# A change to a kernel

A Trainium2 kernel in raw Bass. Each change is traced through the code before it is run; then its result is given, and at the end why.

## The inputs

From the reference program:

~~~python
D_MODEL = 1024
BATCH = 1
SEQ = 1024
DEPTH = 1
DEC_BATCH = 8
DEC_SEQ = 1
PAST_LEN = 8192
PAGE_SIZE = 128
MIX_WIDTH = D_MODEL
LRU_WIDTH = (3 * MIX_WIDTH) // 8
LRU_HEADS = 6
LRU_HEAD_DIM = LRU_WIDTH // LRU_HEADS
CONV_WIDTH = 4
LRU_C = 8.0
MLSTM_WIDTH = (3 * MIX_WIDTH) // 8
MLSTM_HEADS = 4
MLSTM_HEAD_DIM = MLSTM_WIDTH // MLSTM_HEADS
MLSTM_CHUNK = 128
POOL_WIDTH = MIX_WIDTH - LRU_WIDTH - MLSTM_WIDTH
POOL_WINDOWS = (2, 4, 8, 16)
POOL_GROUPS = 4
POOL_GROUP_DIM = POOL_WIDTH // POOL_GROUPS
POOL_BUF = 15
D_FF = 4 * D_MODEL
EPS = 1e-6
IN_COLS = 2 * LRU_WIDTH + 4 * MLSTM_WIDTH + 2 * MLSTM_HEADS + POOL_WIDTH
kernel_name = "hybrid_rglru_mlstm_pool_decode_step"
~~~

The reference program's inputs, by name, type and shape:

~~~text
x_prompt: float32 [1, 1024, 1024]
x_sample: float32 [8, 1, 1024]
state_lru_h: float32 [1, 8, 384]
state_lru_conv: float32 [1, 8, 3, 384]
state_mlstm_C: float32 [1, 8, 4, 96, 96]
state_mlstm_n: float32 [1, 8, 4, 96]
state_mlstm_m: float32 [1, 8, 4]
state_pool: float32 [1, 8, 15, 256]
c_prompt: float32 [1, 1024]
c_sample: float32 [8, 1024]
norm1_g: float32 [1, 1024]
norm2_g: float32 [1, 1024]
w_ada: float32 [1, 1024, 6144]
b_ada: float32 [1, 6144]
w_in: float32 [1, 1024, 2568]
conv_w: float32 [1, 4, 384]
conv_b: float32 [1, 384]
lru_wa: float32 [1, 6, 64, 64]
lru_ba: float32 [1, 6, 64]
lru_wx: float32 [1, 6, 64, 64]
lru_bx: float32 [1, 6, 64]
lru_lam: float32 [1, 384]
mlstm_bi: float32 [1, 4]
mlstm_bf: float32 [1, 4]
mlstm_norm_g: float32 [1, 4, 96]
pool_w: float32 [1, 4, 64, 64]
pool_scale: float32 [1, 4, 64]
w_out: float32 [1, 1024, 1024]
w_ff1: float32 [1, 1024, 4096]
w_ff2: float32 [1, 4096, 1024]
final_g: float32 [1024]
~~~

## The kernel

This version passes the check below. Parts that the changes do not touch are left out, as marked.

~~~python
from contextlib import ExitStack
import numpy as np
import concourse.bass as bass
from concourse import mybir
ALU = mybir.AluOpType
ACT = mybir.ActivationFunctionType
AX_X = mybir.AxisListType.X
F32 = mybir.dt.float32
F32R = mybir.dt.float32r
P = 128
D = 1024
SEQ = 1024
DEC = 8
TOK = SEQ + DEC
CH = TOK // 3
NCH = 3
LAST = CH - DEC
KT = D // P
LRU_T = 3
ML_T = 3
POOL_T = 2
# ... lines 22 to 25 left out
HALVES = ((0, 64), (64, 128))
PBUF = 15
# ... lines 28 to 32 left out
FF_BLOCKS = 4
NADA = 6 * KT
ADA_FIRST = 2 * KT
N_MIX = 2 * LRU_T + 3 * ML_T + POOL_T
N_KQO = LRU_T + 3 * ML_T
N_OUT = KT
N_FF = FF_BLOCKS * 2 * KT
N_UNITS = N_MIX + N_OUT + N_FF
RAW = 4
# ... lines 42 to 45 left out
for _n, _w in (("g1", KT), ("g2", KT), ("gf", KT), ("b_ada", NADA), ("conv_w", LRU_T * CONV), ("conv_b", LRU_T),
               ("ba", LRU_T), ("bx", LRU_T), ("lam", LRU_T), ("pool_scale", POOL_T), ("inv_win", POOL_T),
               ("ml_g", ML_T), ("fix", POOL_T * PBUF), ("h0", LRU_T * DEC)):
# ... lines 49 to 51 left out
def plan_mix():
    ada = [("ADA", j) for j in range(ADA_FIRST, NADA)]
    first = [(("ADA", k), ("ADA", KT + k), ("N", 0, k)) for k in range(KT)]
    p = []
    before = {2: [("SQ", 0)], 3: [("WV",)], 4: [("NS", 0)] + [f[2] for f in first[:KT // 2]], 6: [("SQ", 1)]}
    for k, steps in enumerate(first):
        p += before.get(k, []) + list(steps if k >= KT // 2 else steps[:2])
    p += [("NS", 1)] + [("N", 1, k) for k in range(KT)] + [("W0",), ("SQ", 2), ("V", 0), ("V", 1), ("V", 2), ("NS", 2)]
    p += [("N", 2, k) for k in range(KT + 1)] + [("V", t) for t in range(3, NLC + 1)]
    def unit(u, between):
        for c in range(NCH):
            p.append(("D", u, c))
            p.extend(between.get(3 * u + c, []))
# ... lines 65 to 84 stand in the diff
    assert not ada
    return p
UNIT_KIND = [("xr", t) for t in range(3)] + [("k", t) for t in range(3)] + [("q", t) for t in range(3)] + \
            [("o", t) for t in range(3)] + [("u", t) for t in range(2)] + [("gr", t) for t in range(3)]
AUX = ["X0", "X1", "X2", "X3", "X4"]
def bank_uses(plan):
    count = {b: 0 for b in AUX}
    use = {}
    def add(key, bank):
        use[key] = (bank, count[bank])
        count[bank] += 1
    for s in plan:
        k = s[0]
        if k == "NS":
            add(s, "X0")
# ... lines 100 to 111 stand in the diff
                    add((*s, g, c), ("X0", "X1", "X2")[c])
        elif k == "S":
            add(("S", s[1]), "X0")
            add(("KT", s[1]), "X3")
        elif k == "AB":
            add(("A", s[1]), "X1")
            add(("B", s[1]), "X2")
        elif k == "U":
            add(s, "X0")
        elif k == "POOL":
            for c in range(NCH):
# ... lines 123 to 129 stand in the diff
        self.sem, self.base, self.off = sem, 0, 0
    @property
    def at(self):
        return self.base + self.off
    def enter(self, i, per):
        self.before, self.per = self.at, per
        self.base, self.off = self.before + i * per, 0
    def leave(self, times):
        assert self.off == self.per, (self.off, self.per)
        self.base, self.off = self.before + times * self.per, 0
def norm_target(c, kt):
    return ("HS", 0, SEQ, DEC) if kt == KT else ("H", kt, c * CH, LAST if c == NCH - 1 else CH)
# ... lines 142 to 155 left out
def build(nc, I, O):
    plan = plan_mix()
    use = bank_uses(plan)
# ... lines 159 to 161 left out
    P_MIX = len(pieces)
    P_NORM = NCH * KT + 1
    P_FF = P_MIX + P_NORM
# ... lines 165 to 174 left out
    PER = NCH * RAW
    N_SQ = NCH * KT
    U_FF = N_MIX + N_OUT
    U_LAST = U_FF + (FF_BLOCKS - 1) * 2 * KT
    U_MID, P_MID = U_FF + 2 * KT, P_FF + NCH * KT
    P_LAST = P_FF + (FF_BLOCKS - 1) * NCH * KT
    N_LD_S = 1 + 4 + 2 * (4 + 1) + 1
    with ExitStack() as ctx:
        SLOT = TOK * 4
# ... lines 184 to 188 left out
        def at(name, shape, off, dt=F32):
            return nc.alloc_sbuf_tensor_at(name, shape, dt, offset=off)
# ... lines 191 to 193 left out
        H_hi = new("H_hi", [P, KT, TOK], F32R)
        H_lo = new("H_lo", [P, KT, TOK], F32R)
        rY = region(2 * KT * SLOT)
        Y_hi = at("Y_hi", [P, KT, TOK], rY, F32R)
        Y_lo = at("Y_lo", [P, KT, TOK], rY + KT * SLOT, F32R)
# ... lines 199 to 202 left out
        X = at("X", [P, KT, TOK], rX)
        slot = [rY + k * SLOT for k in range(2 * KT)]
        X0T = at("X0T", [P, KT, TOK], rY)
        WV_hi = at("WV_hi", [P, KT, VCOLS], slot[8], F32R)
        XR = [at(f"XR{t}", [P, SEQ + CONV - 1], slot[3 + t]) for t in range(3)]
        XC, RG = at("XC", [P, TOK], slot[6]), at("RG", [P, TOK], slot[7])
# ... lines 209 to 215 stand in the diff
        WV_lo = at("WV_lo", [P, KT, VCOLS], rX + KT * VCOLS * 4, F32R)
        VS = [at(f"VS{b}", [P, HEADS, HV], rX + 2 * KT * VCOLS * 4 + 1568 * b) for b in range(2)]
        inx_at = [rX]
# ... lines 219 to 232 left out
        ST = [new(f"ST{b}", [P, TOK]) for b in range(2)]
# ... lines 234 to 265 left out
        DB = [ctx.enter_context(nc.psum_tensor(f"D{c}", [P, 512], F32)) for c in range(NCH)]
# ... lines 267 to 273 left out
        def col(name, k=0, n=1, p0=0, p1=P):
            a = _COLS[name][0] + k
            return COLS[p0:p1, a:a + n]
# ... lines 277 to 288 left out
        def sem(name):
            return ctx.enter_context(nc.semaphore(name))
        d_full = [sem(f"dense{c}_full") for c in range(NCH)]
        d_free = [sem(f"dense{c}_free") for c in range(NCH)]
        x_full = {b: sem(f"{b}_full") for b in AUX}
        x_free = {b: sem(f"{b}_free") for b in AUX}
        raw_in = [sem(f"raw{r}_in") for r in range(RAW)]
        w_hi_ready, w_lo_ready = sem("w_hi_ready"), sem("w_lo_ready")
        full_ready = sem("full_ready")
        hi_ready, lo_ready = sem("hi_ready"), sem("lo_ready")
        sq_ready, ss_done = sem("sq_ready"), sem("ss_done")
        ss1_done = sem("ss1_done")
        ss_zero = sem("ss_zero")
# ... lines 302 to 307 stand in the diff
        wv_hi, wv_lo = sem("wv_hi"), sem("wv_lo")
        v_ready, v8_ready, v8_stored = sem("v_ready"), sem("v8_ready"), sem("v8_stored")
        v_stored = [sem(f"v_stored{b}") for b in range(2)]
        st_stored = [sem(f"st_stored{b}") for b in range(2)]
        ga, gv = sem("gate_rows_act"), sem("gate_rows_dve")
        nm_ready, nm_stored, int_ready, dec_stored, ld_dec = (sem(n) for n in (
            "nm_ready", "nm_stored", "int_ready", "dec_stored", "ld_dec"))
        la, lv = sem("lam_act"), sem("lam_dve")
        xc_ready, ah_ready, m2_ready, mult_ready, h_ready = (sem(n) for n in (
            "xc_ready", "ah_ready", "m2_ready", "mult_ready", "h_ready"))
        ts_stored, u_diff = sem("ts_stored"), sem("u_diff")
        ld_kqv = [sem(f"ld_kqv{b}") for b in range(2)]
        ld_nm, ld_o, ld_mask = sem("ld_nm"), sem("ld_o"), sem("ld_mask")
        ex_ready, ex_exp, s_ready, cn_ready = sem("ex_ready"), sem("ex_exp"), sem("s_ready"), sem("cn_ready")
        z_ready, z_root, hm_ready = sem("z_ready"), sem("z_root"), sem("hm_ready")
        sma_t, sma_e, sr_stored = sem("sma_t"), sem("sma_e"), sem("sr_stored")
        ld_st, ld_s, ld_bdl = sem("ld_state"), sem("ld_s"), sem("ld_bdl")
        smb_h, h_stored, ld_h32 = sem("smb_h"), sem("h_stored"), sem("ld_h32")
        smc_z, smc_root, smc_y, y_stored, ld_y8 = (sem(n) for n in ("smc_z", "smc_root", "smc_y", "y_stored", "ld_y8"))
        fin_ready, out_done = sem("fin_ready"), sem("out_done")
        c_out, s_out = sem("c_out"), sem("s_out")
        def st_count(u, b):
            return sum(v % 2 == b for v in range(LRU_T, u))
        def raw_wait(e, key):
# ... lines 332 to 341 left out
        def wait_full(e, key):
            b, n = use[key]
            e.wait_ge(x_full[b], n + 1)
# ... lines 345 to 348 left out
        def _(sp):
# ... lines 350 to 368 left out
            for dst, name in ((IDN, "ident"), (BDP, "bdp"), (XS, "conv_state"), (UB, "pool_buf"), (GB, "gate_bias"), (M0, "m0")):
                sp.dma_start(dst[:], I[name]).then_inc(ld_small, 16)
            for s in plan:
# ... lines 372 to 390 left out
                elif k == "D" and s[2] == NCH - 1:
                    u = s[1]
                    kind, t = UNIT_KIND[u]
                    if kind in ("k", "q", "o"):
                        for c in range(NCH):
                            sp.wait_ge(d_free[c], u + 1)
# ... lines 397 to 403 stand in the diff
                    c = s[1]
                    b = c % 2
# ... lines 406 to 412 left out
                    if c >= 2:
                        wait_full(sp, ("U", c - 2))
                        wait_full(sp, ("B", c - 2))
                    for src, dst in ((k_d, K96[b]), (q_d, Q96[b])):
                        sp.dma_start(dst[:], src.rearrange("(h d) t -> d h t", d=HD)[:, :, c * LC:(c + 1) * LC]).then_inc(ld_kqv[b], 16)
# ... lines 418 to 421 left out
                elif k == "SMA":
                    sp.wait_ge(h_ready, LRU_T)
# ... lines 424 to 433 left out
                elif k == "SMK":
                    sp.wait_ge(ts_stored, 32)
                    sp.wait_ge(v8_stored, 16)
                    for src, wide_t, t in ((sk_d, K128, K32), (sq_d, Q128, Q32)):
                        for q in range(4):
                            sp.dma_start(wide_t[q::4, :], src.rearrange("b (h d) -> (b h) d", d=HD)).then_inc(ld_s, 16)
                        sp.dma_start(t[:], src.rearrange("b (h d) -> (b h) d", d=HD)).then_inc(ld_s, 16)
# ... lines 441 to 460 left out
            def load_residual(m):
                sp.dma_start(X[:, m, :], I["x"][m * P:(m + 1) * P, :]).then_inc(ld_xres[m], 16)
            wait_full(sp, ("A", NLC - 1))
            wait_full(sp, ("U", NLC - 1))
# ... lines 465 to 467 left out
            sp.wait_ge(x_free[b], n + 1)
            sp.dma_start(O["C_p"], CN[:]).then_inc(c_out, 16)
            sp.wait_ge(full_ready, full_at[("Y", NLC - 1)] + 1)
# ... lines 471 to 474 left out
            sp.wait_ge(h_ready, LRU_T)
# ... lines 476 to 478 left out
            sp.wait_ge(u_small, POOL_T)
            sp.dma_start(O["pool_p"], UO[:]).then_inc(out_done, 16)
            sp.dma_start(O["pool_s"], UB[:]).then_inc(out_done, 16)
            with sp.Fori(0, (N_OUT + N_FF - RAW) // RAW) as g:
                for j in range(RAW):
                    r = (N_MIX + NADA + j) % RAW
                    sp.wait_ge(w_lo_ready, g * RAW + (N_MIX + j + 1))
# ... lines 486 to 488 left out
            sp.dma_start(RAWW[:, (N_UNITS + NADA) % RAW, :], I["W"][N_UNITS - 1]).then_inc(raw_in[(N_UNITS + NADA) % RAW], 16)
# ... lines 490 to 496 left out
        def piece_views(where, f):
            kind, kt, t0, n = where
            hi, lo = (Y_hi, Y_lo) if kind in ("Y", "Y3") else (H_hi, H_lo)
            if kind in ("Y3", "HS"):
                w = ML_T if kind == "Y3" else KT
                return hi[:, kt:kt + w, t0:t0 + n], lo[:, kt:kt + w, t0:t0 + n], \
                    FU[:, f, 0:w * n].rearrange("p (j t) -> p j t", j=w)
            return hi[:, kt, t0:t0 + n], lo[:, kt, t0:t0 + n], FU[:, f, 0:n]
        def views(key):
            return piece_views(target[key], full_at[key] % FUS)
        def norm_pieces(c):
            return range(KT + 1 if c == NCH - 1 else KT)
        def norm2_piece(c, kt):
            n = P_MIX + c * KT + kt
# ... lines 511 to 516 stand in the diff
                if p == paired:
                    out += [(2 * p + k % 2, k // 2, k % 3, 2 * p + k // 3) for k in range(6)]
                else:
                    out += [(j, c, c, j) for j in (2 * p, 2 * p + 1) for c in range(NCH)]
            return out
# ... lines 522 to 530 stand in the diff
            def w_lo(u, raw, s):
                pool.wait_ge(w_hi_ready, u + 1)
                nc.gpsimd.tensor_tensor(W_lo[:, s, :], RAWW[:, raw, :], W_hi[:, s, :].bitcast(F32),
                                        ALU.subtract).then_inc(w_lo_ready, 1)
            def lo(n, hi_v, lo_v, fu_v):
                pool.wait_ge(hi_ready, n + 1)
                nc.gpsimd.tensor_tensor(lo_v, fu_v, hi_v.bitcast(F32), ALU.subtract).then_inc(lo_ready, 1)
            steps = Rise(pool_step)
            def link(ins):
# ... lines 540 to 548 stand in the diff
                                        ALU.add).then_inc(ss_done, 1)
                pool.wait_ge(ss_done, n + 1)
            nc.gpsimd.memset(SS[:], 0.0).then_inc(ss_zero, 1)
            for s in plan:
                k = s[0]
                if k == "WV":
                    pool.wait_ge(wv_hi, 1)
                    nc.gpsimd.tensor_tensor(WV_lo[:], WV_raw[:], WV_hi[:].bitcast(F32), ALU.subtract).then_inc(wv_lo, 1)
                elif k == "W0":
                    w_lo(0, raw_slot(0), 0)
                elif k == "N":
                    lo(full_at[s], *views(s))
                elif k == "D":
                    if s[2] == 0:
                        w_lo(s[1] + 1, raw_slot(s[1] + 1), (s[1] + 1) % 2)
                    if s in full_at:
                        lo(full_at[s], *views(s))
                elif k in ("Y", "YS"):
                    if k == "Y" and s[1] == 0:
                        pool.wait_ge(s_out, 32)
                    lo(full_at[s], *views(s))
# ... lines 570 to 598 stand in the diff
                        v = parts[q][0]
                        w_lo(g * RAW + (first + v), (first + v + NADA) % RAW, (first + v) % 2)
                    if hidden is not None:
                        f = hidden * RAW + j
                        lo(piece + q, tile(Y_hi, f, c * CH, (c + 1) * CH),
# ... lines 604 to 616 stand in the diff
                units(U_FF, g, hidden=g, piece=g * PER + P_FF, paired=0 if g == 0 else None)
            with pool.Fori(0, KT // RAW) as g:
                units(U_FF + KT, g)
            with pool.Fori(0, FF_BLOCKS - 2) as b:
                with pool.Fori(0, KT // RAW) as g:
                    units(U_MID, b * 4 + g, hidden=g, piece=b * (2 * PER) + g * PER + P_MID)
                with pool.Fori(0, KT // RAW) as g:
                    units(U_MID + KT, b * 4 + g)
            with pool.Fori(0, KT // RAW) as g:
                units(U_LAST, g, hidden=g, piece=g * PER + P_LAST)
            units(U_LAST + KT, 0, square=N_SQ)
            units(U_LAST + KT, 1, square=N_SQ + PER, paired=1)
        @block.scalar
        def _(act):
            step = Rise(act_step)
            def link(ins):
                step.off += 1
                ins.then_inc(act_step, 1)
                act.wait_ge(act_step, step.at)
            def w_hi(u, raw, s, landed, bank=NCH - 1, uses=None):
                act.wait_ge(raw_in[raw], landed)
                if not (isinstance(u, int) and u < 2):
                    act.wait_ge(d_full[bank], u - 1 if uses is None else uses)
                nc.scalar.activation(W_hi[:, s, :], RAWW[:, raw, :], ACT.Copy).then_inc(w_hi_ready, 1)
            def hi(n, hi_v, fu_v):
# ... lines 642 to 653 left out
            def root(norm, c):
                wait_full(act, norm)
                nc.scalar.activation(SS[:, c * CH:(c + 1) * CH], bank(norm)[:, 0:CH], ACT.Sqrt, bias=EPT[:], scale=1.0 / D
                                     ).then_inc(free(norm), 1)
# ... lines 658 to 665 left out
            for s in plan:
# ... lines 667 to 684 left out
                elif k == "D":
# ... lines 686 to 689 left out
                    src = DB[c][:, 0:CH]
                    samples = DB[c][:, LAST:CH]
                    if kind == "xr":
# ... lines 693 to 695 left out
                        nc.scalar.activation(XR[t][:, CONV - 1 + a:CONV - 1 + a + n], DB[c][:, 0:n], ACT.Copy).then_inc(d_free[c], 1)
                    elif kind in ("k", "q", "o"):
# ... lines 698 to 703 left out
                        nc.scalar.activation(ST[u % 2][:, a:b], src, fn, scale=scale).then_inc(d_free[c], 1)
                    elif kind == "u":
                        if c == 0:
                            act.wait_ge(st_stored[u % 2], 16 * st_count(min(u, N_KQO), u % 2))
                        nc.scalar.activation(ST[u % 2][:, a:b], src, ACT.Copy).then_inc(d_free[c], 1)
                    else:
# ... lines 710 to 712 left out
                        nc.scalar.activation(GT[:, q % 2, :], src, ACT.Gelu_apprx_tanh).then_inc(d_free[c], 1)
# ... lines 714 to 724 left out
                elif k == "LRUG":
                    t = s[1]
                    for g, (dst, bias) in enumerate(((RG, "ba"), (IG, "bx"))):
                        for c in range(NCH):
                            key = (*s, g, c)
                            wait_full(act, key)
                            nc.scalar.activation(dst[:, c * CH:(c + 1) * CH], bank(key)[:, 0:CH], ACT.Sigmoid,
                                                 bias=col(bias, t)).then_inc(free(key), 1)
                    for c in range(NCH):
                        b, n = use[(*s, 1, c)]
                        act.wait_ge(x_free[b], n + 1)
# ... lines 736 to 744 left out
                elif k == "G1":
                    b, n = use[s]
                    act.wait_ge(x_free[b], n + 1)
# ... lines 748 to 763 left out
                elif k in ("Y", "YS"):
                    hi_key(s)
                elif k == "POOL":
                    for c in range(NCH):
                        hi_key((*s, c))
                elif k == "SMA":
                    act.wait_ge(sma_t, 1)
                    nc.scalar.activation(SR[:, :, 0:2], SR[:, :, 0:2], ACT.Exp).then_inc(sma_e, 1)
                    nc.scalar.activation(SR[:, :, 2], SR[:, :, 3], ACT.Exp, scale=-1.0).then_inc(sma_e, 1)
# ... lines 773 to 779 stand in the diff
                        w, last, use_of = parts[q]
                        w_hi(g * RAW + (first + w), (first + w + NADA) % RAW, (first + w) % 2,
                             g * 16 + 16 * ((first + w + NADA) // RAW + 1), last, g * RAW + (first + use_of + 1))
                    n = g * RAW + (first + v + 1)
                    if hidden is not None:
                        act.wait_ge(d_full[bank], n)
                        act.wait_ge(full_ready, piece + (q - 1))
                        nc.scalar.activation(GT[:, q % 2, :], DB[bank][:, 0:CH], ACT.Relu).then_inc(d_free[bank], 1)
                        hi(piece + q, tile(Y_hi, hidden * RAW + j, c * CH, (c + 1) * CH), FU[:, FF_SLOT[q], 0:CH])
                    if square is not None:
                        act.wait_ge(d_free[bank], n)
# ... lines 791 to 802 stand in the diff
                units(U_FF + KT, g)
            with act.Fori(0, FF_BLOCKS - 2) as b:
                with act.Fori(0, KT // RAW) as g:
                    units(U_MID, b * 4 + g, hidden=g, piece=b * (2 * PER) + g * PER + P_MID)
                with act.Fori(0, KT // RAW) as g:
                    units(U_MID + KT, b * 4 + g)
# ... lines 809 to 817 stand in the diff
            V = nc.vector
            def link(ins):
                step.off += 1
                ins.then_inc(dve_step, 1)
                dve.wait_ge(dve_step, step.at)
            def tell(ins, s, n):
                ins.then_inc(s, 1)
                dve.wait_ge(s, n)
# ... lines 826 to 829 left out
            def put_free(ins, key):
                tell(ins, free(key), use[key][1] + 1)
# ... lines 832 to 844 left out
            def normed(x, c, kt, n, shift, scale):
                f = slot_free(n)
                if kt < KT:
                    _, _, a, w = norm_target(c, kt)
                    one = V.scalar_tensor_tensor(out=FU[:, f, 0:w], in0=x[:, kt, a:a + w], scalar=MOD[:, scale + kt, 0:1],
                                                 in1=SS[:, a:a + w], op0=ALU.mult, op1=ALU.mult)
                    if kt >= SHIFTED:
                        link(one)
                        one = V.tensor_scalar(FU[:, f, 0:w], FU[:, f, 0:w], MOD[:, shift + kt, 0:1], None, ALU.add)
                    one.then_inc(full_ready, 1)
                else:
                    v = FU[:, f, 0:KT * DEC].rearrange("p (k b) -> p k b", k=KT)
                    link(V.tensor_tensor(v, x[:, :, SEQ:], over(SS[:, SEQ:], KT), ALU.mult))
                    link(V.tensor_tensor(v, v, MOD[:, scale:scale + KT, 1:], ALU.mult))
                    V.tensor_tensor(v, v, MOD[:, shift:shift + KT, 1:], ALU.add).then_inc(full_ready, 1)
            def inverse_root(norm, c):
                b, n = use[norm]
                dve.wait_ge(x_free[b], n + 1)
                link(V.reciprocal(SS[:, c * CH:(c + 1) * CH], SS[:, c * CH:(c + 1) * CH]))
# ... lines 864 to 875 left out
            for s in plan:
# ... lines 877 to 940 left out
                elif k == "LRUC":
                    t = s[1]
                    link(V.memset(XR[t][:, 0:CONV - 1], 0.0))
                    for c in range(NCH):
                        dve.wait_ge(d_free[c], t + 1)
# ... lines 946 to 970 left out
                elif k == "D" and UNIT_KIND[s[1]][0] == "gr":
                    _, u, c = s
                    t, n = UNIT_KIND[u][1], full_at[s]
                    dve.wait_ge(d_free[c], u + 1)
# ... lines 975 to 977 left out
                elif k == "TS":
                    for w in range(2):
                        wait_full(dve, ("TS", w))
                        put_free(V.tensor_copy(QK8[:, w, :], bank(("TS", w))[0:DEC, 0:HEADS * HD]), ("TS", w))
# ... lines 982 to 992 left out
                    put_free(V.tensor_tensor(KW[:], heads(bank(("KT", c))[:, 0:HEADS * HD]), wide(colh(1, c), HD), ALU.mult), ("KT", c))
# ... lines 994 to 996 left out
                elif k == "AB":
                    c = s[1]
                    A, B = ("A", c), ("B", c)
                    wait_full(dve, B)
                    put_free(V.tensor_tensor(T1[:], bank(B)[:, 0:HEADS * HV].rearrange("p (h v) -> p h v", h=HEADS),
                                             wide(colh(2, c), HV), ALU.mult), B)
                    wait_full(dve, A)
# ... lines 1004 to 1008 left out
                    if c >= 4:
                        dve.wait_ge(x_full["X3"], use[("Y", c - 4)][1] + 1)
# ... lines 1011 to 1021 left out
                elif k in ("Y", "YS"):
# ... lines 1023 to 1034 left out
                    tell(one, full_ready, n + 1)
                    dve.sem_inc(free(s), 1)
                elif k == "POOLV":
                    j = s[1]
                    u = N_MIX - LRU_T - POOL_T + j
                    for c in range(NCH):
                        dve.wait_ge(d_free[c], u + 1)
                    U = ST[u % 2]
                    tell(V.tensor_copy(UO[:, j, :], U[:, SEQ - PBUF:SEQ]), u_kept, j + 1)
                    link(V.tensor_copy(UB[:, j, :, PBUF], U[:, SEQ:]))
                    for (p0, p1), win in zip(HALVES, WINS[2 * j:2 * j + 2]):
                        link(V.tensor_reduce(UM[p0:p1, :], UB[p0:p1, j, :, PBUF + 1 - win:], AX_X, ALU.add))
                        one = V.scalar_tensor_tensor(out=U[p0:p1, SEQ:], in0=UM[p0:p1, :], scalar=col("inv_win", j, 1, p0, p1),
                                                     in1=U[p0:p1, SEQ:], op0=ALU.mult, op1=ALU.subtract)
                        if p0 == 0:
# ... lines 1050 to 1055 stand in the diff
                        n = full_at[(*s, c)]
                        f = slot_free(n)
                        wait_full(dve, (*s, c))
                        tell(V.tensor_scalar(FU[:, f, 0:CH], bank((*s, c))[:, 0:CH], col("pool_scale", j), None, ALU.mult),
                             full_ready, n + 1)
                        dve.sem_inc(free((*s, c)), 1)
                elif k == "SMA":
                    link(V.tensor_tensor(SR[:, :, 1], GR[:, R_LF, 0:DEC], M0[:], ALU.add))
                    link(V.tensor_tensor(SR[:, :, 3], SR[:, :, 1], GR[:, R_I, 0:DEC], ALU.max))
                    link(V.tensor_tensor(SR[:, :, 1], SR[:, :, 1], SR[:, :, 3], ALU.subtract))
                    tell(V.tensor_tensor(SR[:, :, 0], GR[:, R_I, 0:DEC], SR[:, :, 3], ALU.subtract), sma_t, 1)
                elif k == "SMB":
# ... lines 1068 to 1084 left out
                    else:
                        tell(one, smb_h, 1)
                elif k == "SMC":
# ... lines 1088 to 1091 left out
                    link(V.tensor_scalar(H32[:], H32[:], D32[:, 3:4], None, ALU.mult))
                    link(V.tensor_tensor(T32[:], H32[:], H32[:], ALU.mult))
                    tell(V.tensor_reduce(D32[:, 4:5], T32[:], AX_X, ALU.add), smc_z, 1)
# ... lines 1095 to 1101 stand in the diff
                        dve.wait_ge(d_free[bank], n)
                        slot_free(piece + q)
                        V.tensor_tensor(FU[:, FF_SLOT[q], 0:CH], GT[:, q % 2, :], GT[:, q % 2, :], ALU.mult).then_inc(full_ready, 1)
                        continue
                    gate, tiles = residual
                    m_x, m_g = tiles * RAW + j, tiles * RAW + (gate + j)
                    dve.wait_ge(d_full[bank], n)
                    w = CH
                    if c == NCH - 1:
                        w = LAST
                        link(V.tensor_tensor(T8[:], DB[bank][:, LAST:CH], tile(MOD, m_g, 1, DEC + 1), ALU.mult))
# ... lines 1113 to 1126 stand in the diff
                step.enter(g, 2 * RAW)
                units(U_FF + KT, g, residual=(5 * KT, g))
                step.leave(KT // RAW)
            before = step.at
            with dve.Fori(0, FF_BLOCKS - 2) as b:
                with dve.Fori(0, KT // RAW) as g:
                    units(U_MID, b * 4 + g, hidden=g, piece=b * (2 * PER) + g * PER + P_MID)
                with dve.Fori(0, KT // RAW) as g:
                    step.base, step.off = b * (4 * RAW) + g * (2 * RAW) + before, 0
                    units(U_MID + KT, b * 4 + g, residual=(5 * KT, g))
                    assert step.off == 2 * RAW
            step.base, step.off = before + (FF_BLOCKS - 2) * 4 * RAW, 0
# ... lines 1139 to 1151 stand in the diff
            def take(key):
                b, n = use[key]
                if n:
                    pe.wait_ge(x_free[b], n)
                return XB[b]
            def done(ins, key):
                ins.then_inc(x_full[use[key][0]], 1)
# ... lines 1159 to 1164 left out
            def sum_squares(key, c, added, upto):
                pe.wait_ge(added, upto)
                ps = take(key)
                done(T.matmul(ps[:, 0:CH], ONE[:], SS[:, c * CH:(c + 1) * CH], start=True, stop=True), key)
# ... lines 1169 to 1179 left out
            for s in plan:
# ... lines 1181 to 1198 left out
                elif k == "D":
                    _, u, c = s
                    pe.wait_ge(w_lo_ready, u + 1)
                    if u:
                        pe.wait_ge(d_free[c], u)
                    dense(u, u % 2, c, H_hi, H_lo)
                elif k == "G1":
                    b, n = use[("V", NLC)]
                    pe.wait_ge(x_free[b], n + 1)
# ... lines 1208 to 1226 left out
                elif k == "LRUG":
# ... lines 1228 to 1230 left out
                    for g in range(2):
                        for c in range(NCH):
                            key = (*s, g, c)
                            done(T.matmul(take(key)[:, 0:CH], BDL[:, g * LRU_T + t, :], XC[:, c * CH:(c + 1) * CH], start=True, stop=True), key)
                elif k == "TS":
                    pe.wait_ge(d_free[NCH - 1], 3 + 2 * ML_T)
# ... lines 1237 to 1253 left out
                elif k == "AB":
# ... lines 1255 to 1258 left out
                    else:
                        bk, n = use[("U", c - 1)]
                        pe.wait_ge(x_free[bk], n + 1)
# ... lines 1262 to 1266 left out
                    pe.wait_ge(x_free[bk], n + 1)
# ... lines 1268 to 1271 left out
                elif k == "U":
                    c = s[1]
                    bk, n = use[("KT", c)]
                    pe.wait_ge(x_free[bk], n + 1)
# ... lines 1276 to 1279 left out
                elif k == "Y":
# ... lines 1281 to 1287 left out
                elif k == "YS":
                    pe.wait_ge(ld_y8, 16)
                    ps = take(s)
                    for j in range(ML_T):
                        one = T.transpose(ps[:, j * DEC:(j + 1) * DEC], HS8[:, j * P:(j + 1) * P], IDN[0:DEC, 0:DEC])
                    done(one, s)
# ... lines 1294 to 1305 stand in the diff
                        pe.wait_ge(w_lo_ready, g * 2 + (first + j + 1))
# ... lines 1307 to 1315 stand in the diff
            def ff2(b, u, p, pairs):
                with pe.Fori(*pairs) as g:
# ... lines 1318 to 1325 stand in the diff
            with pe.Fori(0, FF_BLOCKS - 2) as b:
                ff1(b, U_MID, (0, KT // 2))
# ... lines 1328 to 1335 stand in the diff
    a = {k: np.ascontiguousarray(v) for k, v in inputs.items()}
    f32 = np.float32
    def units(w):
        k, n = w.shape
        return w.reshape(k // P, P, n // P, P).transpose(2, 1, 0, 3).reshape(n // P, P, (k // P) * P)
# ... lines 1341 to 1355 left out
    inv_win = (1.0 / win).T.astype(f32)
    t = np.arange(PBUF)
    fix = (win[:, :, None] / np.minimum(t + 1, win[:, :, None])).transpose(1, 0, 2).reshape(P, POOL_T * PBUF).astype(f32)
# ... lines 1359 to 1393 left out
    I = {n[3:]: nc.dram_tensor(n, v.shape, mybir.dt.from_np(v.dtype), kind="ExternalInput").ap() for n, v in arrays.items()}
# ... lines 1395 to 1410 left out
~~~

## The check

Each version is built for the chip and then run in the instruction-level simulator with its race detector on. The run must end, and the outputs must be finite and agree with the reference within bounds. A version can fail by a data race, a semaphore race, a deadlock, NaN or inf, wrong values, a read of memory that it has not written, or a refusal by the build. The simulator fills memory that was never written with NaN and refuses most reads of bytes that still belong to an earlier tile.

## Change 1, to the kernel above

~~~diff
--- before.py
+++ after.py
@@ -65,20 +65,19 @@
             if c < 2 and ada:
                 p.append(ada.pop(0))
     after = {0: [("G1",)], 1: [("G2",)], 3: [("G3",)], 4: [("LRUC", 0)], 5: [("G4",)],
-             7: [("LRUG", 0)], 8: [("LRUA", 0)], 9: [("LRUM", 0), ("LRUC", 1)],
-             11: [("LRUG", 1)], 12: [("LRUA", 1)], 13: [("LRUM", 1), ("LRUC", 2)],
-             15: [("LRUG", 2)], 16: [("LRUA", 2)], 17: [("LRUM", 2)], 18: [("SMA",)],
+             6: [("LRUG", 0)], 7: [("LRUA", 0)], 8: [("LRUM", 0)], 9: [("LRUC", 1)],
+             11: [("LRUG", 1)], 12: [("LRUA", 1)], 13: [("LRUM", 1)], 14: [("LRUC", 2)],
+             16: [("LRUG", 2)], 17: [("LRUA", 2)], 18: [("LRUM", 2)], 19: [("SMA",)],
              26: [("TS",), ("LD", 0)]}
     o = 3 * N_KQO - 3 * ML_T
-    starts = (-1, 2, 4, 7, 10, 13, 15, 18)
-    for i, at in enumerate(starts):
+    for i, at in enumerate((0, 3, 5, 8, 10, 13, 16, 19)):
         after.setdefault(o + at, []).extend([("S", i)] + [("LD", i + 1)] * (i + 1 < NLC))
         after.setdefault(o + at + 1, []).append(("AB", i))
         after.setdefault(o + at + 2, []).insert(0, ("U", i))
-    for at, steps in ((0, [("SMK",)]), (3, [("SMB", 0)]), (5, [("SMB", 1)]), (6, [("SMB", 2)]), (7, [("SMB", 3)]),
-                      (9, [("LDO", 0), ("SMC",)]), (10, [("Y", 0)]), (11, [("Y", 1), ("YS",)]),
-                      (12, [("POOLV", 0), ("Y", 2)]), (14, [("Y", 3), ("POOL", 0)]), (15, [("POOLV", 1)]), (16, [("Y", 4)]),
-                      (18, [("Y", 5), ("POOL", 1)]), (20, [("Y", 6)]), (22, [("Y", 7)])):
+    for at, steps in ((0, [("SMK",)]), (2, [("SMB", 0)]), (3, [("SMB", 1)]), (7, [("SMB", 2)]), (8, [("SMB", 3)]),
+                      (9, [("LDO", 0)]), (10, [("SMC",), ("Y", 0)]), (12, [("Y", 1), ("POOLV", 0)]),
+                      (14, [("YS",)]), (15, [("Y", 2), ("POOLV", 1)]), (16, [("Y", 3)]), (17, [("POOL", 0)]), (18, [("POOL", 1), ("Y", 4)]),
+                      (19, [("Y", 5)]), (21, [("Y", 6)]), (22, [("Y", 7)])):
         after.setdefault(o + at, []).extend(steps)
     for u in range(N_MIX):
         unit(u, after)
@@ -100,12 +99,12 @@
         elif k == "V":
             add(s, ("X1", "X2")[s[1] % 2])
         elif k == "ADA":
-            add(s, "X3" if s[1] < KT else "X4")
+            add(s, "X3" if (s[1] < KT if s[1] < ADA_FIRST else s[1] % 2 == 0) else "X4")
         elif k in ("G1", "G2", "G3", "G4", "Y", "YS"):
             add(s, "X3")
         elif k == "TS":
             for w in range(2):
-                add(("TS", w), "X3")
+                add(("TS", w), ("X3", "X4")[w])
         elif k == "LRUG":
             for g in range(2):
                 for c in range(NCH):
@@ -123,7 +122,7 @@
                 add((*s, c), ("X1", "X2")[c % 2])
     for n in (2, 3):
         for c in range(NCH):
-            add(("NORM", n, c), "X0")
+            add(("NORM", n, c), ("X0", "X1", "X2")[c])
     return use
 class Rise:
     def __init__(self, sem):
@@ -209,7 +208,7 @@
         IG, AG, TH = at("IG", [P, TOK], slot[11]), at("AG", [P, TOK], slot[12]), at("TH", [P, TOK], slot[13])
         BT, MU = at("BT", [P, TOK], slot[14]), at("MU", [P, TOK], slot[15])
         HS = [at(f"HS{t}", [P, TOK], slot[8 + t]) for t in range(3)]
-        PA = [at(f"PA{j}", [P, TOK], slot[14 + j]) for j in range(2)]
+        PA = [at(f"PA{j}", [P, TOK], slot[1 + j]) for j in range(2)]
         PB = [at(f"PB{j}", [P, TOK], slot[6 + j]) for j in range(2)]
         OUTN = at("OUTN", [P, KT, TOK], rY)
         WV_raw = at("WV_raw", [P, KT, VCOLS], rX)
@@ -302,6 +301,7 @@
         act_step, dve_step = sem("act_step"), sem("dve_step")
         ld_x = [sem(f"ld_x{c}") for c in range(NCH)]
         pool_step, u_small, u_kept = sem("pool_step"), sem("u_small"), sem("u_kept")
+        u1_diff = sem("u1_diff")
         ld_cols, ld_small, ld_c, ld_wv = sem("ld_cols"), sem("ld_small"), sem("ld_c"), sem("ld_wv")
         ld_xres = [sem(f"ld_xres{m}") for m in range(KT)]
         ones_ready, sig_c, c_ready = sem("ones_ready"), sem("sig_c"), sem("c_ready")
@@ -397,7 +397,9 @@
                         dst = {"k": k_d, "q": q_d, "o": o_d}[kind]
                         sp.dma_start(dst[t * P:(t + 1) * P, :], ST[u % 2][:, 0:SEQ]).then_inc(st_stored[u % 2], 16)
                 elif k == "TS":
-                    sp.wait_ge(x_free["X3"], use[("TS", 1)][1] + 1)
+                    for w in range(2):
+                        b, n = use[("TS", w)]
+                        sp.wait_ge(x_free[b], n + 1)
                     sp.dma_start(sk_d, QK8[:, 0, :]).then_inc(ts_stored, 16)
                     sp.dma_start(sq_d, QK8[:, 1, :]).then_inc(ts_stored, 16)
                 elif k == "LD":
@@ -511,6 +513,23 @@
             return n, *piece_views(norm_target(c, kt), n % FUS)
         def norm_done(c):
             return (c + 1) * KT + (c == NCH - 1)
+        def u_unit(j):
+            return N_MIX - LRU_T - POOL_T + j
+        def pool_windows(e, j, link):
+            U, A, B = ST[u_unit(j) % 2], PA[j], PB[j]
+            def doubled(dst, src, by, p0):
+                link(e.tensor_tensor(dst[p0:P, by:SEQ], src[p0:P, by:SEQ], src[p0:P, 0:SEQ - by], ALU.add))
+                link(e.tensor_copy(dst[p0:P, 0:by], src[p0:P, 0:by]))
+            upper = HALVES[1][0]
+            doubled(A, U, 1, 0)
+            if j == 0:
+                doubled(B, A, 2, upper)
+            else:
+                doubled(B, A, 2, 0)
+                doubled(A, B, 4, 0)
+                doubled(B, A, 8, upper)
+            for (p0, p1), src in zip(HALVES, (A, B)):
+                link(e.tensor_tensor(src[p0:p1, 0:PBUF], src[p0:p1, 0:PBUF], col("fix", j * PBUF, PBUF, p0, p1), ALU.mult))
         def steps_of(paired=None):
             out = []
             for p in range(2):
@@ -522,9 +541,11 @@
         def next_parts(paired):
             out = {}
             for p in range(2):
-                out[6 * p] = (2 * p + 1, NCH - 1, 2 * p - 1)
+                if p or paired != 0:
+                    out[6 * p] = (2 * p + 1, NCH - 1, 2 * p - 1)
                 out[6 * p + 5 if p == paired else 6 * p + 3] = (2 * p + 2, 1 if p == paired else NCH - 1, 2 * p + (p == paired))
             return out
+        WOVEN = ([], [], [], range(0, 3), range(3, 6), range(6, KT))
         FF_SLOT = [(P_FF + q) % FUS for q in range(PER)]
         @block.gpsimd
         def _(pool):
@@ -540,9 +561,6 @@
                 steps.off += 1
                 ins.then_inc(pool_step, 1)
                 pool.wait_ge(pool_step, steps.at)
-            def doubled(dst, src, by, p0, p1):
-                link(nc.gpsimd.tensor_tensor(dst[p0:p1, by:SEQ], src[p0:p1, by:SEQ], src[p0:p1, 0:SEQ - by], ALU.add))
-                link(nc.gpsimd.tensor_copy(dst[p0:p1, 0:by], src[p0:p1, 0:by]))
             def add_square(n, c, s):
                 pool.wait_ge(sq_ready, n + (N_SQ + 1))
                 nc.gpsimd.tensor_tensor(SS[:, c * CH:(c + 1) * CH], SS[:, c * CH:(c + 1) * CH], SQ[:, s, :],
@@ -570,29 +588,20 @@
                 elif k == "POOL":
                     for c in range(NCH):
                         lo(full_at[(*s, c)], *views((*s, c)))
-                elif k == "POOLV":
-                    j = s[1]
-                    u = N_MIX - LRU_T - POOL_T + j
-                    wait_full(pool, ("YS",))
+                elif s == ("POOLV", 0):
+                    pool.wait_ge(h_ready, LRU_T)
                     for c in range(NCH):
-                        pool.wait_ge(d_free[c], u + 1)
-                    U, A, B = ST[u % 2], PA[j], PB[j]
-                    doubled(A, U, 1, 0, P)
-                    if j == 0:
-                        doubled(B, A, 2, HALVES[1][0], P)
-                    else:
-                        doubled(B, A, 2, 0, P)
-                        doubled(A, B, 4, 0, P)
-                        doubled(B, A, 8, HALVES[1][0], P)
-                    pool.wait_ge(u_kept, j + 1)
-                    for e, ((p0, p1), src) in enumerate(zip(HALVES, (A, B))):
-                        link(nc.gpsimd.tensor_tensor(src[p0:p1, 0:PBUF], src[p0:p1, 0:PBUF], col("fix", j * PBUF, PBUF, p0, p1), ALU.mult))
-                        link(nc.gpsimd.tensor_scalar(src[p0:p1, 0:SEQ], src[p0:p1, 0:SEQ], col("inv_win", j, 1, p0, p1), None, ALU.mult))
+                        pool.wait_ge(d_free[c], u_unit(0) + 1)
+                    pool_windows(nc.gpsimd, 0, link)
+                    pool.wait_ge(u_kept, 1)
+                    U = ST[u_unit(0) % 2]
+                    for e, ((p0, p1), src) in enumerate(zip(HALVES, (PA[0], PB[0]))):
+                        link(nc.gpsimd.tensor_scalar(src[p0:p1, 0:SEQ], src[p0:p1, 0:SEQ], col("inv_win", 0, 1, p0, p1), None, ALU.mult))
                         nc.gpsimd.tensor_tensor(U[p0:p1, 0:SEQ], src[p0:p1, 0:SEQ], U[p0:p1, 0:SEQ], ALU.subtract).then_inc(u_diff, 1)
-                        pool.wait_ge(u_diff, 2 * j + e + 1)
+                        pool.wait_ge(u_diff, e + 1)
             def clear():
                 nc.gpsimd.memset(SS[:], 0.0).then_inc(ss_zero, 1)
-            def units(first, g, hidden=None, piece=None, square=None, paired=None):
+            def units(first, g, hidden=None, piece=None, square=None, paired=None, between=None):
                 parts = next_parts(paired)
                 for q, (j, c, _, _) in enumerate(steps_of(paired)):
                     if q in parts:
@@ -604,13 +613,18 @@
                            tile(Y_lo, f, c * CH, (c + 1) * CH), FU[:, FF_SLOT[q], 0:CH])
                     if square is not None:
                         add_square(square + q, c, q % 2)
+                    if between is not None and q >= 6:
+                        between(q - 6)
             clear()
             pool.wait_ge(ss_zero, 2)
             units(N_MIX, 0, square=0)
-            units(N_MIX, 1, square=PER, paired=1)
-            for c in range(NCH):
-                for kt in norm_pieces(c):
+            def lows(c, kts):
+                for kt in kts:
                     lo(*norm2_piece(c, kt))
+            units(N_MIX, 1, square=PER, paired=1, between=lambda k: lows(0, WOVEN[k]))
+            w_lo(U_FF + 1, (U_FF + 1 + NADA) % RAW, 1)
+            for c in range(1, NCH):
+                lows(c, norm_pieces(c))
             clear()
             pool.wait_ge(ss_zero, 3)
             for g in range(KT // RAW):
@@ -773,7 +787,7 @@
                 elif k == "SMC":
                     act.wait_ge(smc_z, 1)
                     nc.scalar.activation(D32[:, 5:6], D32[:, 4:5], ACT.Sqrt, bias=EPT[0:DEC * HEADS, :], scale=1.0 / HD).then_inc(smc_root, 1)
-            def units(first, g, hidden=None, piece=None, square=None, paired=None):
+            def units(first, g, hidden=None, piece=None, square=None, paired=None, between=None):
                 parts = next_parts(paired)
                 for q, (j, c, bank, v) in enumerate(steps_of(paired)):
                     if q in parts:
@@ -791,12 +805,25 @@
                         if square + q >= 2:
                             act.wait_ge(ss_done, square + (q - 1))
                         nc.scalar.activation(SQ[:, q % 2, :], tile(X, g * RAW + j, c * CH, (c + 1) * CH), ACT.Square).then_inc(sq_ready, 1)
+                    if between is not None and q >= 6:
+                        between(q - 6)
             units(N_MIX, 0, square=0)
-            units(N_MIX, 1, square=PER, paired=1)
-            for c in range(NCH):
-                root(("NORM", 2, c), c)
-                for kt in norm_pieces(c):
+            def roots(n, k):
+                for c in {2: (0,), 4: (1,), 5: (2,)}.get(k, ()):
+                    root(("NORM", n, c), c)
+            def highs(c, kts):
+                for kt in kts:
                     hi_norm(*norm2_piece(c, kt), 3 * KT, kt)
+            def after_out(k):
+                if k < 5:
+                    roots(2, k)
+                highs(0, WOVEN[k])
+            units(N_MIX, 1, square=PER, paired=1, between=after_out)
+            u = U_FF + 1
+            w_hi(u, (u + NADA) % RAW, u % 2, 16 * ((u + NADA) // RAW + 1))
+            root(("NORM", 2, 2), 2)
+            for c in range(1, NCH):
+                highs(c, norm_pieces(c))
             for g in range(KT // RAW):
                 units(U_FF, g, hidden=g, piece=g * PER + P_FF, paired=0 if g == 0 else None)
             with act.Fori(0, KT // RAW) as g:
@@ -809,9 +836,7 @@
             with act.Fori(0, KT // RAW) as g:
                 units(U_LAST, g, hidden=g, piece=g * PER + P_LAST)
             units(U_LAST + KT, 0, square=N_SQ)
-            units(U_LAST + KT, 1, square=N_SQ + PER, paired=1)
-            for c in range(NCH):
-                root(("NORM", 3, c), c)
+            units(U_LAST + KT, 1, square=N_SQ + PER, paired=1, between=lambda k: roots(3, k))
         @block.vector
         def _(dve):
             step = Rise(dve_step)
@@ -1050,6 +1075,11 @@
                             link(one)
                         else:
                             tell(one, u_small, j + 1)
+                    if j == 1:
+                        pool_windows(V, 1, link)
+                        for e, ((p0, p1), src) in enumerate(zip(HALVES, (PA[1], PB[1]))):
+                            tell(V.scalar_tensor_tensor(out=U[p0:p1, 0:SEQ], in0=src[p0:p1, 0:SEQ], scalar=col("inv_win", 1, 1, p0, p1),
+                                                        in1=U[p0:p1, 0:SEQ], op0=ALU.mult, op1=ALU.subtract), u1_diff, e + 1)
                 elif k == "POOL":
                     j = s[1]
                     for c in range(NCH):
@@ -1095,7 +1125,7 @@
                     dve.wait_ge(smc_root, 1)
                     link(V.reciprocal(D32[:, 6:7], D32[:, 5:6]))
                     tell(V.tensor_scalar(H32[:], H32[:], D32[:, 6:7], None, ALU.mult), smc_y, 1)
-            def units(first, g, residual=None, hidden=None, piece=None, paired=None):
+            def units(first, g, residual=None, hidden=None, piece=None, paired=None, between=None):
                 for q, (j, c, bank, v) in enumerate(steps_of(paired)):
                     a, n = c * CH, g * RAW + (first + v + 1)
                     if hidden is not None:
@@ -1113,14 +1143,22 @@
                         link(V.tensor_tensor(tile(X, m_x, SEQ, TOK), tile(X, m_x, SEQ, TOK), T8[:], ALU.add))
                     tell(V.scalar_tensor_tensor(out=tile(X, m_x, a, a + w), in0=DB[bank][:, 0:w], scalar=tile(MOD, m_g, 0, 1),
                                                 in1=tile(X, m_x, a, a + w), op0=ALU.mult, op1=ALU.add), d_free[bank], n)
+                    if between is not None and q >= 6:
+                        between(q - 6)
+            def pieces2(c, kts):
+                for kt in kts:
+                    normed(X, c, kt, P_MIX + c * KT + kt, 3 * KT, 4 * KT)
+            def after_out(k):
+                if k == 2:
+                    inverse_root(("NORM", 2, 0), 0)
+                pieces2(0, WOVEN[k])
             for g in range(N_OUT // RAW):
                 for m in range(g * RAW, (g + 1) * RAW):
                     dve.wait_ge(ld_xres[m], 16)
-                units(N_MIX, g, residual=(2 * KT, g), paired=1 if g else None)
-            for c in range(NCH):
+                units(N_MIX, g, residual=(2 * KT, g), paired=1 if g else None, between=after_out if g else None)
+            for c in range(1, NCH):
                 inverse_root(("NORM", 2, c), c)
-                for kt in norm_pieces(c):
-                    normed(X, c, kt, P_MIX + c * KT + kt, 3 * KT, 4 * KT)
+                pieces2(c, norm_pieces(c))
             for g in range(KT // RAW):
                 units(U_FF, g, hidden=g, piece=g * PER + P_FF, paired=0 if g == 0 else None)
             with dve.Fori(0, KT // RAW) as g:
@@ -1139,13 +1177,19 @@
             with dve.Fori(0, KT // RAW) as g:
                 units(U_LAST, g, hidden=g, piece=g * PER + P_LAST)
             units(U_LAST + KT, 0, residual=(5 * KT, 0))
-            units(U_LAST + KT, 1, residual=(5 * KT, 1), paired=1)
-            for c in range(NCH):
-                inverse_root(("NORM", 3, c), c)
-                for kt in range(KT):
+            def final(c, kts):
+                for kt in kts:
                     a, b = c * CH, (c + 1) * CH
                     V.scalar_tensor_tensor(out=OUTN[:, kt, a:b], in0=X[:, kt, a:b], scalar=col("gf", kt), in1=SS[:, a:b],
                                            op0=ALU.mult, op1=ALU.mult).then_inc(fin_ready, 1)
+            def after_last(k):
+                if k == 2:
+                    inverse_root(("NORM", 3, 0), 0)
+                final(0, WOVEN[k])
+            units(U_LAST + KT, 1, residual=(5 * KT, 1), paired=1, between=after_last)
+            for c in range(1, NCH):
+                inverse_root(("NORM", 3, c), c)
+                final(c, range(KT))
         @block.tensor
         def _(pe):
             T = nc.tensor
@@ -1294,12 +1338,12 @@
                 elif k == "POOL":
                     j = s[1]
                     u = N_MIX - LRU_T - POOL_T + j
-                    pe.wait_ge(u_diff, 2 * (j + 1))
+                    pe.wait_ge((u_diff, u1_diff)[j], 2)
                     pe.wait_ge(u_small, j + 1)
                     for c in range(NCH):
                         key = (*s, c)
                         done(T.matmul(take(key)[:, 0:CH], BDP[:, j, :], ST[u % 2][:, c * CH:(c + 1) * CH], start=True, stop=True), key)
-            def units(first, g, hi, lo, ready, paired=False):
+            def units(first, g, hi, lo, ready, paired=False, norm=None):
                 for k in range(2 * NCH):
                     j, c, bank, v = (k % 2, k // 2, k % 3, k // 3) if paired else (k // 3, k % 3, k % 3, k // 3)
                     if k == 0 or k == (1 if paired else NCH):
@@ -1307,9 +1351,10 @@
                     pe.wait_ge(lo_ready, ready(c))
                     pe.wait_ge(d_free[bank], g * 2 + (first + v))
                     dense(g * 2 + (first + j), (first + j) % 2, c, hi, lo, bank)
-            def norm(key, base):
-                for c in range(NCH):
-                    sum_squares(("NORM", key, c), c, ss_done, base + NCH * (KT - 2) + 2 * (c + 1))
+                    if norm is not None and k in (2, 4, 5):
+                        n, base = norm
+                        done_c = (2, 4, 5).index(k)
+                        sum_squares(("NORM", n, done_c), done_c, ss_done, base + NCH * (KT - 2) + 2 * (done_c + 1))
             def ff1(b, u, pairs):
                 with pe.Fori(*pairs) as g:
                     units(u, b * KT + g, H_hi, H_lo, lambda c: P_MIX + norm_done(c))
@@ -1318,8 +1363,7 @@
                     units(u, b * KT + g, Y_hi, Y_lo, lambda c: b * (2 * PER) + (p + NCH * (KT - 1) + c + 1))
             with pe.Fori(0, N_OUT // 2 - 1) as g:
                 units(N_MIX, g, Y_hi, Y_lo, lambda c: P_MIX)
-            units(N_MIX, N_OUT // 2 - 1, Y_hi, Y_lo, lambda c: P_MIX, paired=True)
-            norm(2, 0)
+            units(N_MIX, N_OUT // 2 - 1, Y_hi, Y_lo, lambda c: P_MIX, paired=True, norm=(2, 0))
             units(U_FF, 0, H_hi, H_lo, lambda c: P_MIX + norm_done(c), paired=True)
             ff1(0, U_FF, (1, KT // 2))
             ff2(0, U_FF + KT, P_FF, (0, KT // 2))
@@ -1328,8 +1372,7 @@
                 ff2(b, U_MID + KT, P_MID, (0, KT // 2))
             ff1(0, U_LAST, (0, KT // 2))
             ff2(0, U_LAST + KT, P_LAST, (0, KT // 2 - 1))
-            units(U_LAST + KT, KT // 2 - 1, Y_hi, Y_lo, lambda c: P_LAST + NCH * (KT - 1) + c + 1, paired=True)
-            norm(3, N_SQ)
+            units(U_LAST + KT, KT // 2 - 1, Y_hi, Y_lo, lambda c: P_LAST + NCH * (KT - 1) + c + 1, paired=True, norm=(3, N_SQ))
 def kernel(**inputs):
     import concourse.bacc as bacc
     from concourse.bass_utils import run_bass_kernel_spmd
~~~

### Trace

**Step 1. Hunks in order.**
- - Plan: LRUG/LRUA/LRUM/LRUC, SMA, S/AB/U, SMB, SMC, Y, YS and POOL change index.
- Banks: ADA j≥16 alternates X3/X4; TS takes X3 and X4; NORM takes X0, X1, X2.
- PA moves from slots 14, 15 to slots 1, 2.
- New semaphore `u1_diff`; SP's TS wait covers both banks.
- New helpers `u_unit` and `pool_windows`; `next_parts` drops entry 0 when `paired == 0`; new `WOVEN`.
- Pool: POOLV 1 is removed, POOLV 0 waits `h_ready`; lows are woven in; an explicit `w_lo(U_FF + 1, ...)` is added.
- ACT: roots and highs are woven in; an explicit `w_hi` is added for U_FF+1.
- DVE: POOLV 1 windows; norm 2 and the final output are woven in.
- PE: POOL 1 waits `u1_diff`; sums of squares move inside the paired units.

**Step 2. Plan order.** o = 36 - 9 = 27. S falls at 27, 30, 32, 35, 37, 40, 43, 46; AB one later; U two later. Does LD c still follow U c-2? LD 3 is at 32, where the list is U 1, S 2, LD 3. LD 5 is at 37 after U 3, and LD 7 at 43 after U 5 at 42. AB 4 (38) waits for Y 0 (37), AB 5 (41) for Y 1 (39), AB 6 (44) for Y 2 (42), AB 7 (47) for Y 3 (43). Y 7 (49) follows AB 7. Unit 12 ends at 38 and POOLV 0 is at 39; unit 13 ends at 41 and POOLV 1 is at 42. Every printed wait looks backwards in the plan. SP's SMB and SMC bodies are left out.

**Step 3. PA in slots 1 and 2.** These are Y_hi tiles 1 and 2. If the recurrent outputs take tiles 0 to 2 (the target lines are left out), unit 15 writes slot 1 from index 45. POOL 0 is at 44, and ACT's `hi_key` for it needs DVE's `full_ready`, which needs PE's matmul, which needs `u_diff` at 2, after Pool's last read of PA[0]. For PA[1], POOL 1 at 45 precedes unit 16 at 48 and hangs on `u1_diff`. PB[0] overlies XC and PB[1] overlies RG; `pool.wait_ge(h_ready, LRU_T)` stands for the end of the scans. DVE ran those scans itself. The overlays hold.

**Step 4. POOLV 1 on DVE.** Windows: A=2, B=4, A=8, upper B=16; the halves take A and B. Operands of each op start at the same partition, so the quadrant warning is not met, and `link` orders each dependent op. The copy to UO is told complete before U is overwritten. PE waits `(u_diff, u1_diff)[j]` at 2, and each of the two counts reaches 2.

**Step 5. Banks.** TS: SP reads `use[("TS", w)]` for each w, and DVE uses `bank`. NORM: PE goes through `take`, ACT through `free(norm)`, DVE through `use[norm]`; all are keyed. Any hard-coded bank in the left-out ADA and TS lines cannot be seen.

**Step 6. Woven norm 2.** Group 1 of the output units gives q = 6 + k. Pool's add for k=1 brings `ss_done` to 12 + 8 = 20. PE waits 18 + 2 = 20 after k=2, 22 after k=4, 24 after k=5. Chunk 0 is complete at k=1, chunk 1 at k=3, chunk 2 at k=5, so the counts fit. ACT at k=2 waits for NORM(2,0); PE issues it after dense k=2, which needs only earlier DVE frees. DVE's `inverse_root` at k=2 waits for ACT's root, which waits for DVE's own k=2 residual, already told. At k=3 DVE makes pieces 0 to 2, ACT highs them and Pool lows them after its add; no engine waits on a later step. `WOVEN` covers 0–2, 3–5, 6–7: eight pieces. No cycle turns up, and SS columns of different chunks are disjoint.

**Step 7. The weight halves pulled forward.** N_MIX = 6 + 9 + 2 = 17, N_OUT = 8, so U_FF = 25 and U_FF + 1 = 26. The removed entry of `next_parts(0)` was (1, 2, -1). In ACT it gave slot (25+1) % 2 = 0 and a wait `d_full[2]` ≥ 25 + (-1) + 1 = 25. The replacement `w_hi(u, (u + NADA) % RAW, u % 2, ...)` gives slot 26 % 2 = 0 and the default wait u - 1 = 25. ACT's half agrees.

Pool's removed entry used `(first + v) % 2` = 0. The replacement is `w_lo(U_FF + 1, (U_FF + 1 + NADA) % RAW, 1)`, and the signature is `w_lo(u, raw, s)`. So s is 1, against ACT's 0.

The instruction therefore computes `W_lo[:, 1, :]` from raw unit 26 minus `W_hi[:, 1, :]`. Slot 1 belongs to unit 25: the q=11 part (4, 1, 3) wrote unit 21 + 4 = 25 into slot 25 % 2 = 1, and PE's `dense(..., (first + j) % 2, ...)` with first=25, j=0 reads slot 1.

**Step 8. Is that write ordered with PE's reads of unit 25?** Pool's order: w_lo(25) at q=11 makes `w_lo_ready` 26; then the add for q=11; then lows(0, 6..7), making `lo_ready` P_MIX + 8; then the w_lo into slot 1. PE enters `units(U_FF, 0, ..., paired=True)`. At k=0 it waits `w_lo_ready` ≥ 26 (the same formula as k=1's, with j=0), `lo_ready` ≥ P_MIX + norm_done(0) = P_MIX + 8, and `d_free[0]`. All of these can be met before Pool's new write starts or ends.

In the other direction, Pool's write waits only `w_hi_ready` ≥ 27. ACT's w_hi for 26 waits `raw_in` and `d_full[2]` ≥ 25, which the last output dense supplies, before unit 25. Neither side waits for the other, so PE's k=0 read of `W_lo[:, 1, :]` and Pool's write of it are unordered. The Trainium skill's architecture overview says engines run in parallel and synchronize only through semaphores. The body of `dense` is left out, but PE's wait on `w_lo_ready` is there for its low-half read.

**Step 9. Values.** At k=1 PE waits `w_lo_ready` ≥ 27 and then reads slot 0, which still holds unit 24's low half. At k=2 and k=4 it reads slot 1, now raw 26 minus hi 25. Those are ordered and wrong: the low half becomes a full-size difference of two weight tiles. The output would be finite but wrong as well.

**Step 10. Woven norm 3.** `final` replaces the old loop with the same KT pieces per chunk. ACT's roots(3, k) at 2, 4, 5 match PE's order, and DVE's chunk 0 root is at k=2. PE's base is N_SQ = 24, giving 44, 46, 48. It closes.

**Step 11. Weighing.** The slot literal in Pool's `w_lo(U_FF + 1, ..., 1)` is the fault. The unordered pair, PE's k=0 read against Pool's write to slot 1, exists on every schedule and occurs while the kernel runs; the wrong values would only be seen at the final comparison. The forecast is a data race on W_lo slot 1, with wrong values as the second possibility.

Verdict before the run: it fails with a data race (chance of passing: 3 in 100).

### Result

The version failed with a data race.

~~~text
RaceCondition: Single-core race (core 0)
READ(W_lo_55) without proper synchronization with prior op WRITE(W_lo_55) which is Pool instruction #126, but this READ is only synchronized with Pool instructions through #125.
Prior Instruction I-771 :  PL TensorTensor wait:S[w_hi_ready]>=27 out=[dt.float32r@W_lo_55_set+1024:[[2048, 128], [1, 1024]]] in=[dt.float32@RAWW_53_set+2048:[[4096, 128], [1, 1024]], dt.float32@W_hi_54_set+1024:[[2048, 128], [1, 1024]]] op=AluOpType.subtract  update:S[w_lo_ready]++1
Current Instruction I-7926 :  PE Matmult out=[dt.float32@D0_set:[[512, 128], [1, 344]]] in=[dt.float32r@H_hi_49_set:[[8256, 128], [1, 344]], dt.float32r@W_lo_55_set+1024:[[2048, 128], [1, 128]]] start_tensor_calc=False stop_tensor_calc=False tile_size=(128, 128) tile_position=(0, 0) 
~~~

## Trying a fix

Step 7 found this fault. Pool's I-771 waits `w_hi_ready` at 27 and writes `W_lo` at +1024, slot 1, where unit 26 belongs in slot 0; PE's I-7926 reads that slot for unit 25, the pair of step 8. The literal slot must become 26 % 2.

~~~diff
--- before.py
+++ after.py
@@ -623,5 +623,5 @@
                     lo(*norm2_piece(c, kt))
             units(N_MIX, 1, square=PER, paired=1, between=lambda k: lows(0, WOVEN[k]))
-            w_lo(U_FF + 1, (U_FF + 1 + NADA) % RAW, 1)
+            w_lo(U_FF + 1, (U_FF + 1 + NADA) % RAW, (U_FF + 1) % 2)
             for c in range(1, NCH):
                 lows(c, norm_pieces(c))
~~~

The patched write goes to slot 0, which matches ACT's half and PE's read behind `w_lo_ready` at 27. Unit 24's last read of slot 0 is covered by ACT's wait for `d_full[2]` at 25, which precedes `w_hi_ready` 27. No count moves. The remaining risk is a second fault hidden by the first, in the reordered plan, the new PA slots or the woven norms, since several target and load lines are left out. Chance of passing: 83 in 100.

The patched version passed the check.

The pass confirms that the slot was the only fault this check stops at. The patch cures it: the write goes to slot 0, where PE reads unit 26 after `w_lo_ready` 27, and no wait is added. Nothing is given up; the weight halves stay pulled forward, and ACT's matching line already uses `u % 2`. The moved steps were tested only together, and the patched version was not run on a chip.

## Why change 1 failed

The deciding rule, from the code and the message: a read and a write of the same bytes on two engines need an order through semaphores, in one direction or the other. PE's wait on `w_lo_ready` for unit 25 counts only up to that unit's own low half, and Pool's write waits for nothing that follows PE's reads for unit 25.

Before the change, `next_parts` gave this write and its slot came from `(first + v) % 2`, which is 0. A chip would be harmed too: by the Trainium skill's architecture overview engines synchronize only through semaphores, and even in a lucky order the values of step 9 would be wrong (not run).

The trace in hindsight. The forecast was right. Steps 7 and 8 decided it and hold: U_FF = 17 + 8 = 25, slot 26 % 2 = 0 and q=11's unit 25 recount to the same numbers, and the message prints the pair that step 8 named.

Step 8 inferred the read inside the left-out `dense`; the message shows `W_lo` as a PE operand. Step 2's SMB bodies, step 3's target lines and step 5's hard-coded banks rested on left-out lines. The pass of the patched version, with one changed line, settles those doubts for the simulator. The wrong values of step 9 were not run by themselves; they come from the same literal, so the patched version does not have them.

To carry over. When a double-buffered load is hoisted out of a loop by hand, compute its slot from the unit number and compare it with the slot that the other producer and the consumer use; then check that the consumer's wait covers that write, and that the write is ordered after the last read of what the slot held before.
